# A change to a kernel

A Trainium2 kernel in raw Bass. Each change is traced through the code before it is run; then its result is given, and at the end why.

## The inputs

From the reference program:

~~~python
D_MODEL = 1024
BATCH = 1
SEQ = 512
DEPTH = 2
DEC_BATCH = 1
DEC_SEQ = 64
PAST_LEN = 1024
CHUNK = 64
HEAD_DIM = 64
A_HEADS = 4
A_WIDTH = A_HEADS * HEAD_DIM
A_BAND_CHUNKS = 8
A_WINDOW = A_BAND_CHUNKS * CHUNK
REL_MAX = 128
REL_SIZE = REL_MAX + CHUNK
B_HEADS = 8
B_WIDTH = B_HEADS * HEAD_DIM
Q_BLOCK = 128
C_GROUPS = 4
C_GROUP_W = 64
C_WIDTH = C_GROUPS * C_GROUP_W
C_CHUNK = 128
N_BRANCH = 3
P_TOTAL = 3 * A_WIDTH + 3 * B_WIDTH + B_HEADS + 2 * C_WIDTH + N_BRANCH * D_MODEL
D_FF = 2752
FFN_RES = 0.5
N_MOD = 9
RMS_EPS = 1e-6
NEG_INF = -1e30
FORGET_BIAS_INIT = 3.0
kernel_name = "hybrid_streaming_encoder_step"
_drawn_inputs = setup_inputs
def setup_inputs(seed: int = 0) -> dict:
    key = jax.random.key(seed)
    ks = jax.random.split(key, 26)
    def nrm(k, shape, s=1.0):
        return jax.random.normal(k, shape, jnp.float32) * s
    a_rows = min(A_WINDOW, PAST_LEN)
    return {
        "x_prompt": nrm(ks[0], (BATCH, SEQ, D_MODEL)),
        "x_sample": nrm(ks[1], (DEC_BATCH, DEC_SEQ, D_MODEL)),
        "c_prompt": nrm(ks[2], (BATCH, D_MODEL)),
        "c_sample": nrm(ks[3], (DEC_BATCH, D_MODEL)),
        "cache_a_k": nrm(ks[4], (DEPTH, DEC_BATCH, a_rows, A_HEADS, HEAD_DIM)),
        "cache_a_v": nrm(ks[5], (DEPTH, DEC_BATCH, a_rows, A_HEADS, HEAD_DIM)),
        "cache_b_k": nrm(ks[6], (DEPTH, DEC_BATCH, PAST_LEN, B_HEADS, HEAD_DIM)),
        "cache_b_v": nrm(ks[7], (DEPTH, DEC_BATCH, PAST_LEN, B_HEADS, HEAD_DIM)),
        "cache_b_logf": jax.nn.log_sigmoid(FORGET_BIAS_INIT + nrm(ks[8], (DEPTH, DEC_BATCH, PAST_LEN, B_HEADS))),
        "w_ada": nrm(ks[9], (DEPTH, D_MODEL, N_MOD * D_MODEL), 0.5 * D_MODEL ** -0.5),
        "b_ada": nrm(ks[10], (DEPTH, N_MOD * D_MODEL), 0.02),
        "norm_g": 1.0 + nrm(ks[11], (DEPTH, 6, D_MODEL), 0.01),
        "ffn_w1": nrm(ks[12], (DEPTH, 2, D_MODEL, 2 * D_FF), D_MODEL ** -0.5),
        "ffn_w2": nrm(ks[13], (DEPTH, 2, D_FF, D_MODEL), D_FF ** -0.5),
        "w_in": nrm(ks[14], (DEPTH, D_MODEL, P_TOTAL), D_MODEL ** -0.5),
        "b_forget": FORGET_BIAS_INIT + nrm(ks[15], (DEPTH, B_HEADS), 0.1),
        "b_gate": nrm(ks[16], (DEPTH, N_BRANCH * D_MODEL), 0.02),
        "a_rel_bias": nrm(ks[17], (DEPTH, A_HEADS, REL_SIZE), 0.5),
        "c_vnorm_g": 1.0 + nrm(ks[18], (DEPTH, C_WIDTH), 0.01),
        "c_spatial_w": nrm(ks[19], (DEPTH, C_GROUPS, C_CHUNK, C_CHUNK), C_CHUNK ** -0.5),
        "c_spatial_b": 1.0 + nrm(ks[20], (DEPTH, C_GROUPS, C_CHUNK), 0.1),
        "w_br_a": nrm(ks[21], (DEPTH, A_WIDTH, D_MODEL), A_WIDTH ** -0.5),
        "w_br_b": nrm(ks[22], (DEPTH, B_WIDTH, D_MODEL), B_WIDTH ** -0.5),
        "w_br_c": nrm(ks[23], (DEPTH, C_WIDTH, D_MODEL), C_WIDTH ** -0.5),
        "w_out": nrm(ks[24], (DEPTH, D_MODEL, D_MODEL), D_MODEL ** -0.5),
    }
def setup_inputs(seed=0):
    import zlib
    import numpy as np
    out = dict(_drawn_inputs(seed))
    spreads = {}
    factors = {'cache_b_logf': 46.388,
     'norm_g': 5.156,
     'b_gate': 8.0,
     'a_rel_bias': 3.011,
     'c_vnorm_g': 22.884,
     'cache_b_v': 3.444,
     'b_forget': 4.128}
    for name, (base, spread) in spreads.items():
        noise = np.random.default_rng([zlib.crc32(name.encode()), seed]).standard_normal(out[name].shape)
        drawn = base * np.exp(spread * noise) if base else spread * noise
        out[name] = jnp.asarray(drawn.astype(out[name].dtype))
    for name, factor in factors.items():
        out[name] = (out[name] * factor).astype(out[name].dtype)
    return out
~~~

## The kernel

This version passes the check below. Parts that the changes do not touch are left out, as marked.

~~~python
import itertools
import numpy as np
import concourse.bass as bass
from concourse import mybir
F32 = mybir.dt.float32
F32R = mybir.dt.float32r
ACT = mybir.ActivationFunctionType
ALU = mybir.AluOpType
AXX = mybir.AxisListType.X
P = 128
D_MODEL = 1024
SEQ = 512
DEC = 64
TOK = SEQ + DEC
HALF = TOK // 2
# ... lines 16 to 24 left out
KD = D_MODEL // P
KF = -(-D_FF // P)
# ... lines 27 to 34 left out
UNITS = 10
TWINS = UNITS // 2
# ... lines 37 to 42 left out
NCONST, NMASK = 2, 3
IDENT, ONES = range(NCONST)
TRI_GT, CAUSAL, TRI_LE = range(NMASK)
SH = 2
XW = 608
# ... lines 48 to 50 left out
CHUNK_TILES = KD
# ... lines 52 to 56 left out
CHUNKS = [("f1a", F1_CHUNKS), ("f2a", KF), ("tri", 3 * (NP + 1)), ("uc", 2), ("gate", 4 * KD), ("out", KD),
          ("f1b", F1_CHUNKS), ("f2b", KF)]
GROUPS = [("f1a", KF - 1, KF - 1), ("f2a", KD // 2, KD // 2), ("tri", 2 * NP + 1, NP + 1), ("uc", 1, 1),
          ("gate", 3 * KD, 3 * KD), ("out", 4, 3), ("f1b", KF - 1, KF - 1), ("f2b", KD // 2, KD // 2)]
# ... lines 61 to 65 left out
ADA_STAGES = [((0, "f1a"), (2, 4, 3)), ((0, "f2a"), (5, 7)), ((0, "gate"), (6,)), ((0, "f1b"), (8, 10, 9)),
              ((0, "f2b"), (11, 13)), ((1, "f1a"), (12, 14, 15)), ((1, "f2a"), (16,)), ((1, "gate"), ()),
              ((1, "f1b"), (17,)), ((1, "f2b"), ())]
AFTER_PAIRS = ((0, "gate"), (1, "f1b"))
def ada_units():
    half, units, at = 0, [], {}
    for stage, mods in ADA_STAGES:
        at[stage] = len(units)
        for part in (0, 1) if mods else ():
            half ^= part
            units += [(stage, half, m * KD + t) for m in mods for t in range(KD)]
    at[None] = len(units)
# ... lines 78 to 95 left out
    at, base = [0] * (len(counts[0]) - 1), {}
    for name, *n in counts:
        base[name] = tuple(at)
        at = [x + y for x, y in zip(at, n)]
    return base, tuple(at)
CHUNK_AT, (CHUNK_N,) = running(CHUNKS)
GROUP_AT, GROUP_N = running(GROUPS)
# ... lines 103 to 107 left out
def f2_count(l, ab, o):
    inside = [u for u in range(KD) if f2_tiles(u)[-1] % CHUNK_TILES != CHUNK_TILES - 1]
    return (2 * l + (ab == "b")) * len(inside) + sum(u <= o for u in inside)
BOTH = (0, 1)
# ... lines 112 to 118 stand in the diff
OUT_HALVED = (KD - 3, KD - 2, KD - 1)
OUT_PIECES = [(o, BOTH) for o in range(KD - 3)] + [(o, (b,)) for b in BOTH for o in OUT_HALVED]
PIECES = (F2_PIECES, OUT_PIECES, F2_PIECES)
PIECE_AT = (0, len(F2_PIECES), len(F2_PIECES) + len(OUT_PIECES))
N_PIECES = sum(len(x) for x in PIECES)
# ... lines 124 to 127 left out
H_GROUPS = ((0, 1), (1, 2), (2, 4), (4, 6), (6, 8))
OUT_H = ((0, 4), (4, 6), (6, 8))
def pieces(j, b=None):
# ... lines 131 to 139 stand in the diff
    return slice(b * HALF, (b + 1) * HALF)
def moving(b):
    return columns(0) if b == 0 else slice(HALF, TOK + SH)
# ... lines 143 to 147 left out
def f2_chunks_begun(o):
    return (o + 1) * KF // CHUNK_TILES - o * KF // CHUNK_TILES
class Signal:
    def __init__(self, nc, name, per_layer, slots=0, step=1):
        self.sem = nc.alloc_semaphore(name)
        self.per_layer, self.slots, self.step = per_layer, slots, step
    def done(self, l, n):
        return (l * self.per_layer + n + 1) * self.step + self.slots
# ... lines 156 to 158 left out
SAMPLE = 1
SU = 2 * SAMPLE
S_PART = 4
# ... lines 162 to 173 stand in the diff
    return out
def taken_at(st, part):
    done, end = STAGE_ENDS[st - 1] if st else LEAD, st * TRI + (part + 1) * KD
    for step, n in enumerate(stage_work(st)):
        done += n
        if done >= end:
            at = step - len(HEAD_WORK)
            unit = HEAD_UNITS[step] if at < 0 else 2 + 2 * (at // 4) + (0, 1, 1, 2)[at % 4]
            return min(UNITS - 1, unit + (part == 1))
# ... lines 183 to 193 left out
def sample_blocks(part, cached):
    blocks = [(b, P) for b in range(cached // P)] + [(cached // P, DEC)]
    return blocks[:S_PART] if part == 0 else blocks[S_PART:]
def last_segment(st):
    return min(st + 1, B_PAIRS) * SEGS_B + max(0, st + 1 - B_PAIRS) * SEGS_A - 1
SOFTMAXES = [u for u in range(UNITS) if u != SU + 1]
# ... lines 200 to 202 left out
def last_user(u):
    n = SOFTMAXES.index(u) - PROBS
    v = SOFTMAXES[n] + (SOFTMAXES[n] == SU)
    return v if n >= 0 else v - UNITS
def build_program(nc, ins, outs):
# ... lines 208 to 223 left out
    acc_y = sb("acc_y", [P, XW], at=xl_at)
    sq = sb("sq", [P, 2, XW], at=xl_at + 2 * XW * 4)
# ... lines 226 to 238 left out
    const = sb("const", [P, NCONST, P])
# ... lines 240 to 249 left out
    hid_hi = sb("hid_hi", [P, KF, TOK], F32R, at=big)
    hid_lo = sb("hid_lo", [P, KF - 1, TOK], F32R, at=big + KF * TOK * 4)
# ... lines 252 to 254 left out
    sq_h = sb("sq_h", [P, KD, TOK], at=big + 5 * TOK * 4)
    sq_in = sb("sq_in", [P, KD, XW], at=xl_at)
# ... lines 257 to 274 left out
    at = [att]
# ... lines 276 to 308 left out
    ps = nc.alloc_psum_tensor("ps", [P, 8, 512], F32)
    pair = [ps[:, 2 * p:2 * p + 2, 0:HALF] for p in range(4)]
    sum_y = [ps[:, bank, 0:HALF] for bank in (4, 7)]
# ... lines 312 to 326 left out
    S = lambda *a, **k: Signal(nc, *a, **k)
# ... lines 328 to 330 left out
    chunk_done = S("chunk_done", 0)
    acc_free = [S(f"acc_free{s}", GROUP_N[s], 1) for s in (0, 1)]
# ... lines 333 to 361 left out
    sq_ready = S("sq_ready", N_PIECES)
    z_half = S("z_half", 3)
    y_added = S("y_added", N_PIECES, 2)
    sum_y_ready = S("sum_y_ready", 6)
# ... lines 366 to 371 left out
    sq_h_ready = S("sq_h_ready", 6 * KD)
# ... lines 373 to 433 left out
    def x_index(n, b, k):
        return (n * 2 + b) * KD + k
# ... lines 436 to 438 left out
        at = (l * N_MOD + 3 * n) * KD
# ... lines 440 to 448 left out
    def _(sp):
# ... lines 450 to 455 left out
        def first_ada(m, half):
            part = 2 * m + half
            sp.dma_start(ada_first[:, part, :, :], ins["ada_first"][part * KD:(part + 1) * KD, :, :]
                         .rearrange("k p n -> p k n")).then_inc(first_full[part].sem, 16)
        def row_of(name, index):
            return ins[name][index:index + 1, :, :].rearrange("a p n -> (a p) n")
        def mixer_inputs(l):
            sp.wait_ge(ada_used.sem, ada_used.done(0, ADA_ENDS[l, "f2a"] - 1))
# ... lines 464 to 484 left out
        for l in range(DEPTH):
# ... lines 486 to 510 left out
            for i in range(KF):
                load(l, "f2b", i, ins["f2"], l * 2 * KF + KF + i)
                if i == TAIL_AT:
                    exchange_tail(l, 1)
        for b in BOTH:
            for k0, k1 in OUT_H:
                sp.wait_ge(h_ready.sem, h_ready.done(DEPTH - 1, h_index(2, b, k1 - 1)))
                sp.dma_start(outs["h"][:, k0:k1, columns(b)], h[:, k0:k1, columns(b)]).then_inc(out_h.sem, 16)
    @block.tensor
    def _(pe):
        credits(pe, [prob_turned, o_summed])
        mm, turn_in = nc.tensor.matmul, nc.tensor.transpose
        def split_tile(out, c, t, hi, lo, cols, first, last, halves=BOTH):
            s = c % SLOTS
            wh, wl = w_hi[:, s, t * P:(t + 1) * P], w_lo[:, s, t * P:(t + 1) * P]
            for n, (w, xx) in enumerate(((wh, hi), (wh, lo), (wl, hi))):
                for b in halves[::-1] if n == 1 else halves:
                    width = cols(b).stop - cols(b).start
                    r = mm(ps[:, 2 * out + b, 0:width], w, xx[:, cols(b)],
                           start=first and n == 0, stop=last and n == 2)
            return r
        def tail_tile(out, c, t, halves):
            s, k = c % SLOTS, KF - 1
            for w in (w_hi, w_lo):
                for b in halves:
                    r = mm(ps[:, 2 * out + b, 0:HALF], w[:, s, t * P:(t + 1) * P], hid_hi[:, k, columns(b)],
                           start=False, stop=w is w_lo)
            return r
        def chunk_ready(c):
            pe.wait_ge(lo_ready.sem, lo_ready.done(0, c))
        def pair_free(l, ph, p, i):
            pe.wait_ge(acc_free[p].sem, acc_free[p].free(l, GROUP_AT[ph][p] + i))
        def whole_chunk(l, ph, i, p, group, hi, lo, cols, gate=None):
            c = chunk(l, ph, i)
            chunk_ready(c)
            pair_free(l, ph, p, group)
            for t in range(KD):
                if gate is not None:
                    gate(t)
                r = split_tile(p, c, t, hi[:, t, :], lo[:, t, :], cols, t == 0, t == KD - 1)
            r.then_inc(chunk_done.sem, 1)
        def x_half(l, ph, s, k, b):
            return split_tile(s, chunk(l, ph, s), k, x_hi[:, k, :], x_lo[:, k, :], moving, k == 0, k == KD - 1, (b,))
# ... lines 554 to 565 stand in the diff
            for b in BOTH:
                r = mm(pair[3][:, b, :], const[:, ONES, :], sq_h[:, 0, columns(b)], start=True, stop=True)
            r.then_inc(sum_h_ready.sem, 1)
        def x_tiles(l, ph, n, b, group, ks):
            for k in ks:
                pe.wait_ge(x_ready.sem, x_ready.done(l, x_index(n, b, k)))
                for s in group:
                    r = x_half(l, ph, s, k, b)
                    if b and k == KD - 1:
                        r.then_inc(chunk_done.sem, 1)
        def first_group(l, ph, n):
            j = (l, n - 1) if n else (l - 1, 2)
            for s in (0, 1):
                chunk_ready(chunk(l, ph, s))
            x_tiles(l, ph, n, 0, (0, 1), (0, 1))
# ... lines 581 to 600 stand in the diff
            chunk_ready(chunk(0, "f1a", 2))
            x_tiles(*at, 0, (2,), (0, 1, 2, 3))
            x_tiles(*at, 0, (0, 1, 2), (4, 5))
            first_ada(2)
# ... lines 605 to 623 stand in the diff
            for b in BOTH:
                r = mm(start_ps[:, b, :], const[:, ONES, :], start_bands[:, columns(b)], start=True, stop=True)
            r.then_inc(start_stat.sem, 1)
        def first_ada(i):
# ... lines 628 to 630 left out
            for k in range(KD):
                for j in range(4):
                    r = mm(first_ps[i][32 * j:32 * j + 32, :], cond_s[:, 2 * k:2 * k + 32],
                           ada_first[:, 2 * m + half, k, j * P:(j + 1) * P], start=k == 0, stop=k == KD - 1)
            r.then_inc(first_used.sem, 1)
        def ada_turn_in(i):
            pe.wait_ge(ada_copied.sem, ada_copied.done(0, i))
            turn_in(first_turn[i], ada_sum[:, i % 2, :], const[:, IDENT, :]).then_inc(ada_turned.sem, 1)
        def ffn(l, ab, n):
# ... lines 640 to 650 left out
                    whole_chunk(l, ph, 2 * i + 1, 1, i, x_hi, x_lo, moving)
                if i == 2 and (l or n):
                    pe.wait_ge(norm_made.sem, norm_made.done(*((l, n - 1) if n else (l - 1, 2))))
# ... lines 654 to 660 stand in the diff
                        chunk_ready(c)
# ... lines 662 to 677 stand in the diff
                    if b == 0 and (t % CHUNK_TILES == 0 or k == 0):
                        chunk_ready(c)
# ... lines 680 to 695 stand in the diff
                            gate=(lambda t: pe.wait_ge(prod_lo.sem, prod_lo.done(l, KF + t))) if i == 0 else None)
            for b in BOTH:
                for i in OUT_HALVED:
                    c, (p, group) = chunk(l, "out", i), y_pair(1, i)
                    if b == 0:
                        chunk_ready(c)
                        if p < 2:
                            pair_free(l, "out", p, group)
                    for k in range(KD):
                        if b and i == KD - 3 and k == 5:
                            sum_of_y(l, 1, 0)
                        r = split_tile(p, c, k, m_hi[:, k, :], m_lo[:, k, :], columns, k == 0, k == KD - 1, (b,))
# ... lines 708 to 718 left out
        def project_tile(l, T, j):
            g, k = j // KD, j % KD
            c, p = chunk(l, "tri", 3 * T + g), g % 2
            if k == 0:
                chunk_ready(c)
                pair_free(l, "tri", p, T if p else 2 * T - 1 + g // 2)
            r = split_tile(p, c, k, x_hi[:, k, :], x_lo[:, k, :], moving, k == 0, k == KD - 1)
            if k == KD - 1:
                r.then_inc(chunk_done.sem, 1)
        def project_more(l, ph, j):
            s, k = j // KD, j % KD
            c = chunk(l, ph, s)
            if k == 0:
                chunk_ready(c)
                pair_free(l, ph, s, 0)
            r = split_tile(s, c, k, x_hi[:, k, :], x_lo[:, k, :], moving, k == 0, k == KD - 1)
# ... lines 735 to 743 left out
        def before_pairs(l):
# ... lines 745 to 749 left out
            for t in range(NT):
                m = P if t < 4 else DEC
                r = turn_in(ps[0:m, 4, t * 8:t * 8 + 8], nxt[0:8, 2, t * P:t * P + m], const[0:8, IDENT, 0:8])
# ... lines 753 to 791 left out
        def stage(l, st, cached, seg0, work):
# ... lines 793 to 811 left out
            def turn(u):
# ... lines 813 to 816 left out
                if u // 2 == SAMPLE:
                    blocks = sample_blocks(u - SU, cached)
                    if blocks[-1][0] >= 2 * S_PART:
                        pe.wait_ge(o_taken.sem, o_taken.free(l, st * TWINS + SAMPLE))
# ... lines 821 to 855 left out
            pe.wait_ge(o_taken.sem, o_taken.free(l, st * TWINS))
# ... lines 857 to 896 left out
        def merge(l):
            for m in range(KD):
# ... lines 899 to 907 left out
                if m == 0:
                    pe.wait_ge(o_taken.sem, o_taken.done(l, NP * TWINS + 1))
# ... lines 910 to 932 left out
    def _(act):
# ... lines 934 to 936 left out
        def split_hi():
            c = begun[0]
            if c == TOTAL:
                return
            begun[0] += 1
            act.wait_ge(raw_full[c % SLOTS].sem, raw_full[c % SLOTS].done(0, c // SLOTS))
            copy(w_hi[:, c % SLOTS, :], w_in[:, c % SLOTS, :]).then_inc(hi_ready.sem, 1)
        def chunk_over(l, ph, i):
            act.wait_ge(chunk_done.sem, chunk_done.done(0, chunk(l, ph, i)))
        def ffn_up(l, ab):
# ... lines 947 to 958 left out
            for i in range(KF - 1):
# ... lines 960 to 963 left out
                else:
                    split_hi()
                    act.wait_ge(acc_free[0].sem, acc_free[0].done(l, GROUP_AT[ph][0] + i - 1))
# ... lines 967 to 970 left out
                copy(hid_hi[:, i, :], hid[:, i, :]).then_inc(prod_hi.sem, 1)
# ... lines 972 to 978 left out
            copy(hid_hi[:, KF - 1, :], tail_hid[:, :]).then_inc(prod_hi.sem, 1)
        def first_raw(l, ab):
            ph = "f1" + ab
            for s, dst in ((1, hid[:, 0, :]), (0, sil[:, 0, :]), (2, sil[:, 1, :])):
# ... lines 983 to 985 left out
                r.then_inc(acc_free[s].sem if s < 2 else alt_taken.sem, 1)
                if s == 1 and (l or ab == "b"):
                    take_bands(*((l, 1) if ab == "b" else (l - 1, 2)))
        def take_bands(l, j):
            act.wait_ge(bands_ready.sem, bands_ready.done(l, j))
            A(two(sq_h[:, 0, :]), pair[3], ACT.Copy, scale=1.0 / BAND).then_inc(bands_taken.sem, 1)
# ... lines 992 to 996 left out
        def evict(l, j, p):
            o, halves = PIECES[j][p]
            n, out = PIECE_AT[j] + p, y_pair(j, o)[0]
            act.wait_ge(y_added.sem, y_added.free(l, n))
            if halves == BOTH:
                A(two(sq[:, n % 2, 0:TOK]), pair[out], ACT.Square).then_inc(sq_ready.sem, 1)
            else:
                A(sq[:, n % 2, columns(halves[0])], pair[out][:, halves[0], :], ACT.Square).then_inc(sq_ready.sem, 1)
# ... lines 1005 to 1007 left out
            if 1 in halves:
                if out < 2:
                    r.then_inc(acc_free[out].sem, 1)
            elif o == KD - 1:
                r.then_inc(z_half.sem, 1)
        def estimate(l, j, b):
            act.wait_ge(sum_y_ready.sem, sum_y_ready.done(l, 2 * j + b))
            A(rms[:, EST, columns(b)], sum_y[b], ACT.Ln, scale=1.0 / D_MODEL, bias=eps_t[:, 0:1])
            act.drain()
            A(rms[:, EST, columns(b)], rms[:, EST, columns(b)], ACT.Exp, scale=-0.5).then_inc(est_ready.sem, 1)
# ... lines 1018 to 1021 left out
        def square_h(l, j, b, k):
            A(sq_h[:, k, columns(b)], h[:, k, columns(b)], ACT.Square).then_inc(sq_h_ready.sem, 1)
# ... lines 1024 to 1096 left out
        def start_bands_out():
            for k in range(KD // 2):
                A(sq_in[:, k, 0:TOK], h[:, k, :], ACT.Square).then_inc(start_sq.sem, 1)
            act.preload_act_table_set("natural_log_exp_and_others")
            act.wait_ge(start_summed.sem, start_summed.done(0, 0))
            A(two(start_bands[:, :]), start_ps, ACT.Copy, scale=1.0 / BAND).then_inc(start_taken.sem, 1)
# ... lines 1103 to 1107 left out
        def before_pairs(l):
            for s in range(3):
# ... lines 1110 to 1112 left out
                if s < 2:
                    r.then_inc(acc_free[s].sem, 1)
# ... lines 1115 to 1159 left out
        def stage(l, st, cached, seg0, o_tile, last):
# ... lines 1161 to 1171 left out
            def take_turned(u):
# ... lines 1173 to 1175 left out
                act.wait_ge(o_summed.sem, o_summed.free(l, st * TWINS + u // 2))
# ... lines 1177 to 1188 left out
            def take_o(pair_no):
                _, i, m, _, _, _ = unit_shape(2 * pair_no, cached)
                n = st * TWINS + pair_no
# ... lines 1192 to 1195 left out
            for u in range(UNITS):
# ... lines 1197 to 1201 left out
                if 1 < u < UNITS - 2:
# ... lines 1203 to 1205 left out
                if u in (3, 6):
                    split_hi()
                if last and u == UNITS - 3:
# ... lines 1209 to 1213 left out
            take_o(TWINS - 1)
        def merge(l):
            act.preload_act_table(ACT.Sigmoid)
            for m in range(KD):
                g0, g1 = GROUP_AT["gate"]
                for br, (s, group) in enumerate(((0, g0 + 3 * m), (1, g1 + 3 * m), (0, g0 + 3 * m + 1))):
                    if m or br == 2:
                        split_hi()
                    act.wait_ge(acc_free[s].sem, acc_free[s].done(l, group))
                    for g, part in ((0, slice(0, SEQ)), (1, slice(SEQ, TOK))):
                        r = A(sig[:, br, part], sig[:, br, part], ACT.Sigmoid, bias=c_col[:, br, g:g + 1])
                    r.then_inc(sig_ready.sem, 1)
                split_hi()
# ... lines 1227 to 1230 left out
        A(cond_s[:, 0:2 * KD], cond[:, :, :].rearrange("p k g -> p (k g)"), ACT.Silu).then_inc(cond_ready.sem, 1)
        act.wait_ge(c_rows_in.sem, c_rows_in.done(0, 0))
        A(c_rows[:, :], c_rows[:, :], ACT.Silu).then_inc(c_rows_made.sem, 1)
# ... lines 1234 to 1244 stand in the diff
        for k in range(KD):
            make_x(0, 0, 1, k)
        act.wait_ge(ada_added.sem, ada_added.done(0, 3))
        high_shift(0, 0)
        split_hi()
        split_hi()
# ... lines 1251 to 1265 left out
    def _(dve):
        credits(dve, [acc_free[1], y_added, scores_taken, o_taken])
        V = nc.vector
        begun = [0]
        def split_lo():
            c = begun[0]
            if c == TOTAL:
                return
            begun[0] += 1
            s = c % SLOTS
            dve.wait_ge(hi_ready.sem, hi_ready.done(0, c))
            V.tensor_tensor(w_lo[:, s, :], w_in[:, s, :], w_hi[:, s, :], ALU.subtract).then_inc(lo_ready.sem, 1)
# ... lines 1278 to 1293 left out
        def ffn_up(l, ab):
# ... lines 1295 to 1298 left out
            for i in range(KF - 1):
                if i == 0:
                    dve.wait_ge(acc_free[0].sem, acc_free[0].done(l, GROUP_AT[ph][0]))
# ... lines 1302 to 1304 left out
                    dve.wait_ge(acc_free[1].sem, acc_free[1].done(l, GROUP_AT[ph][1]))
# ... lines 1306 to 1308 left out
                    take(hid[:, 1, :], 1, 3).then_inc(acc_free[1].sem, 1)
                elif i == 1:
                    split_lo()
                else:
                    dve.wait_ge(chunk_done.sem, chunk_done.done(0, chunk(l, ph, 2 * i)))
                    take(sil[:, i, :], 0, 2 * (i % 2)).then_inc(acc_free[0].sem, 1)
# ... lines 1315 to 1317 left out
                    take(hid[:, i, :], 1, 2 * (i % 2) + 1).then_inc(acc_free[1].sem, 1)
# ... lines 1319 to 1333 left out
            take(tail_gu[:, :], 0, 2 * (i % 2)).then_inc(acc_free[0].sem, 1)
# ... lines 1335 to 1348 left out
        def add_y(l, j, p):
            o, halves = PIECES[j][p]
            n = PIECE_AT[j] + p
            dve.wait_ge(sq_ready.sem, sq_ready.done(l, n))
            if halves == BOTH:
                total, more = two(acc_y[:, 0:TOK]), two(sq[:, n % 2, 0:TOK])
            else:
                total, more = acc_y[:, columns(halves[0])], sq[:, n % 2, columns(halves[0])]
            if o == 0:
                V.tensor_copy(total, more).then_inc(y_added.sem, 1)
            else:
                dve.wait_ge(y_added.sem, y_added.done(l, n - 1))
                V.tensor_tensor(total, total, more, ALU.add).then_inc(y_added.sem, 1)
# ... lines 1362 to 1364 left out
        def full_tiles(l, j, begin):
# ... lines 1366 to 1369 left out
            for p in pieces(j):
# ... lines 1371 to 1374 left out
                add_y(l, j, p)
# ... lines 1376 to 1384 left out
        def norm_of_y(l, j, b, step):
            cols, n = columns(b), (2 * j + b) * 3 + step
# ... lines 1387 to 1391 left out
            elif step == 1:
                dve.wait_ge(y_norm_step.sem, y_norm_step.done(l, n - 1))
                r = V.scalar_tensor_tensor(out=var, in0=sum_y[b], scalar=D_MODEL * EPS, in1=var, op0=ALU.add,
# ... lines 1395 to 1400 left out
        def norm_of_h(l, j):
            dve.wait_ge(est_h_ready.sem, est_h_ready.done(l, j))
            newton(two(r2[:, :]), two(rms[:, EST, :]), two(rms[:, VAR, :]), pair[3])
            dve.sem_inc(norm_made.sem, 1)
        def scale_z(l, j, b, i):
            k0, k1 = H_GROUPS[i]
            r1 = rms[:, R1:R1 + 1, columns(b)].to_broadcast((P, k1 - k0, HALF))
            if i == 0:
                dve.wait_ge(y_norm_step.sem, y_norm_step.done(l, (2 * j + b) * 3 + 2))
            V.tensor_tensor(z[:, k0:k1, columns(b)], z[:, k0:k1, columns(b)], r1, ALU.mult).then_inc(z_scaled.sem, 1)
        def new_h(l, j, b, i):
            k0, k1 = H_GROUPS[i]
            dve.wait_ge(z_scaled.sem, z_scaled.done(l, h_index(j, b, k0)))
            V.tensor_tensor(h[:, k0:k1, columns(b)], h[:, k0:k1, columns(b)], z[:, k0:k1, columns(b)], ALU.add
                            ).then_inc(h_ready.sem, 1)
        def x_low(l, n, b, k):
            dve.wait_ge(x_high.sem, x_high.done(l, x_index(n, b, k)))
            for _, g, part in spans((b,)):
                r = V.scalar_tensor_tensor(out=x_lo[:, k, part], in0=h[:, k, part],
                                           scalar=pre_scale[:, n, k, g:g + 1], in1=x_hi[:, k, part],
# ... lines 1421 to 1427 stand in the diff
                norm_of_y(l, j, 0, step)
            dve.wait_ge(z_half.sem, z_half.done(l, j))
            if is_last(l, j):
# ... lines 1431 to 1433 left out
                scale_z(l, j, 0, 2)
                new_h(l, j, 0, 1)
                scale_z(l, j, 0, 3)
# ... lines 1437 to 1448 stand in the diff
                scale_z(l, j, 1, 2)
                new_h(l, j, 1, 1)
                scale_z(l, j, 1, 3)
# ... lines 1452 to 1457 left out
            late = pieces(j, 1)
# ... lines 1459 to 1463 left out
            x_low(nl, n, 0, 0)
            new_h(l, j, 0, 2)
            x_low(nl, n, 0, 1)
            for p in late[:-1]:
                add_y(l, j, p)
            split_lo()
            add_y(l, j, late[-1])
            x_low(nl, n, 0, 2)
            scale_z(l, j, 0, 3)
            x_low(nl, n, 0, 3)
            new_h(l, j, 0, 3)
            scale_z(l, j, 0, 4)
            norm_of_y(l, j, 1, 0)
            x_low(nl, n, 0, 4)
            norm_of_y(l, j, 1, 1)
# ... lines 1479 to 1485 stand in the diff
            new_h(l, j, 1, 0)
            x_low(nl, n, 0, 7)
            new_h(l, j, 1, 1)
            scale_z(l, j, 1, 2)
            x_low(nl, n, 1, 0)
            new_h(l, j, 1, 2)
            x_low(nl, n, 1, 1)
            scale_z(l, j, 1, 3)
            x_low(nl, n, 1, 2)
            new_h(l, j, 1, 3)
            x_low(nl, n, 1, 3)
            scale_z(l, j, 1, 4)
            x_low(nl, n, 1, 4)
            new_h(l, j, 1, 4)
            x_low(nl, n, 1, 5)
            x_low(nl, n, 1, 6)
            x_low(nl, n, 1, 7)
            split_lo()
            split_lo()
        def ffn_down(l, ab, j):
            units = f2_units(l, ab)
            def begin(o):
                for _ in range(f2_chunks_begun(o)):
                    split_lo()
# ... lines 1510 to 1512 left out
            if not is_last(l, j):
                split_lo()
                split_lo()
            boundary(l, j)
        def out_down(l):
            full_tiles(l, 1, lambda i: split_lo())
            split_lo()
            split_lo()
# ... lines 1521 to 1524 left out
        def start_squares():
            for k in range(KD // 2, KD):
                V.tensor_tensor(sq_in[:, k, 0:TOK], h[:, k, :], h[:, k, :], ALU.mult).then_inc(start_sq_more.sem, 1)
# ... lines 1528 to 1530 left out
        def ada_add(i):
            m, half = FIRST_PARTS[i]
            dve.wait_ge(ada_turned.sem, ada_turned.done(0, i))
            k0 = m * KD + half * KD // 2
            mine = ada_all[:, k0:k0 + KD // 2, :]
# ... lines 1536 to 1601 left out
        def before_pairs(l):
            norm_of_h(l, 0)
            for group in ((2,), (0, 1)):
                for s in group:
                    dve.wait_ge(*((raw_taken.sem, raw_taken.done(l, 0)) if s == 2 else
                                  (acc_free[s].sem, acc_free[s].done(l, GROUP_AT["tri"][s]))))
# ... lines 1608 to 1613 left out
                dve.sem_inc(nxt_full.sem, len(group))
# ... lines 1615 to 1644 left out
        def take_q(l, T):
# ... lines 1646 to 1649 left out
            V.tensor_scalar(c_col[:, 3, :], shifted(0), HD ** -0.5, None, ALU.mult).then_inc(acc_free[0].sem, 1)
            dve.drain()
            dve.sem_inc(q_scaled.sem, 1)
        def take_k(l, T):
            dve.wait_ge(chunk_done.sem, chunk_done.done(0, chunk(l, "tri", 3 * T + 1)))
            take(nxt[:, 1, :], 1, 4).then_inc(acc_free[1].sem, 1)
            dve.drain()
        def take_v(l, T):
# ... lines 1658 to 1660 left out
            take(nxt[:, 2, :], 0, 5).then_inc(acc_free[0].sem, 1)
            dve.drain()
            dve.sem_inc(v_scaled.sem, 1)
        def take_u(l, c):
# ... lines 1665 to 1667 left out
            take(nxt[:, c, :], c, 6 + c).then_inc(acc_free[c].sem, 1)
# ... lines 1669 to 1683 left out
        def stage(l, st, cached, seg0, o_tile, last):
            base = st * UNITS
            is_b = cached == PAST
            def logits(u):
# ... lines 1688 to 1703 left out
                for k0, k1 in ((0, nk - m), (nk - m, nk)) if is_b and nk > m else ((0, nk),):
                    if not is_b:
                        d = strip[:, hh, 512 - P * i:512 - P * i + nk]
                    elif k0 == nk - m:
# ... lines 1708 to 1710 left out
                    if k0:
                        dve.drain()
                    r = V.tensor_tensor_reduce(prob[:, p, k0:k1], score[hh][:, k0:k1], d, -1.0,
                                               shift if k0 else FAR, ALU.add, ALU.min, shift)
                r.then_inc(scores_taken.sem, 1)
            def sample_logits(p, own, segs):
# ... lines 1717 to 1723 left out
                for e, (k0, k1) in enumerate(segs):
                    dve.wait_ge(scores_ready.sem, scores_ready.done(l, seg0 + segment(SU, e, cached)))
                    if k0:
                        dve.drain()
                    for hh, rows in ((0, slice(0, P)),) if is_b else halves:
                        if not is_b:
                            d = strip[rows, hh, k0 + hh * DEC:k1 + hh * DEC]
                        else:
                            d = own_decay[rows, 0, 0:DEC] if k0 == own else decay_s[rows, k0:k1]
                        shift = row[rows, SHIFT, p:p + 1]
                        r = V.tensor_tensor_reduce(prob[rows, p, k0:k1], score[e % 2][rows, 0:k1 - k0], d, -1.0,
                                                   shift if k0 else FAR, ALU.add, ALU.min, shift)
                    r.then_inc(scores_taken.sem, 1)
            def normalize(u):
                m, nk, p = *unit_shape(u, cached)[2:4], place(u)
                m = P if u == SU else m
                dve.wait_ge(exp_ready.sem, exp_ready.done(l, base + u))
                V.reciprocal(row[0:m, INVERSE, p:p + 1], row[0:m, TOTAL_P, p:p + 1])
                dve.drain()
                V.tensor_scalar(prob[0:m, p, 0:nk], prob[0:m, p, 0:nk], row[0:m, INVERSE, p:p + 1], None, ALU.mult
                                ).then_inc(norm_ready.sem, 2 if u == SU else 1)
            def take_o(pair_no):
                _, i, m, _, _, _ = unit_shape(2 * pair_no, cached)
                n, cols = st * TWINS + pair_no, slice(i * P, i * P + m)
                dve.wait_ge(o_high.sem, o_high.done(l, n + 2 * (n == NP * TWINS - 1)))
# ... lines 1749 to 1752 left out
            else:
                take_u(l, 0)
            split_lo()
# ... lines 1756 to 1762 stand in the diff
                if u and u % 2 == 0:
                    take_o(u // 2 - 1)
                if u == 1:
# ... lines 1766 to 1773 stand in the diff
                    mix_u()
                if last and u == taken_at(st, 1):
                    take_k(l, st + 2)
                if last and u == taken_at(st, 2) - 1:
                    take_v(l, st + 2)
                if last and u == max(UNITS - 3, taken_at(st, 1)):
                    stage_k(l, st + 1)
            if not last:
                for c in (0, 1):
                    dve.wait_ge(o_high.sem, o_high.done(l, NP * TWINS - 1 + c))
                    V.tensor_tensor(o_lo[:, NP + c, :], nxt[:, c, :], o_hi[:, NP + c, :], ALU.subtract
                                    ).then_inc(o_taken.sem, 1)
            take_o(TWINS - 1)
        def merge(l):
            for m in range(KD):
                g0, g1 = GROUP_AT["gate"]
                for br, s in enumerate((0, 1, 0)):
                    if m or br == 2:
                        split_lo()
# ... lines 1793 to 1796 left out
                    V.tensor_tensor(two(sig[:, br, :]), pair[p], two(r2[:, :]), ALU.mult)
                    V.tensor_scalar(c_col[:, br, :], shifted(p), b_gate[:, br, m:m + 1], None, ALU.add
                                    ).then_inc(acc_free[s].sem, 1)
                split_lo()
# ... lines 1801 to 1804 left out
                V.tensor_tensor(two(msum[:, :]), two(sig[:, 0, :]), pair[1], ALU.mult).then_inc(acc_free[1].sem, 1)
                dve.wait_ge(sig_ready.sem, sig_ready.done(l, 3 * m + 1))
                dve.wait_ge(branch_done.sem, branch_done.done(l, 2 * m + 1))
                V.tensor_tensor(two(mtmp[:, :]), two(sig[:, 1, :]), pair[0], ALU.mult).then_inc(acc_free[0].sem, 1)
# ... lines 1809 to 1813 left out
                V.tensor_tensor(two(mtmp[:, :]), two(sig[:, 2, :]), pair[1], ALU.mult).then_inc(acc_free[1].sem, 1)
# ... lines 1815 to 1818 left out
            modulated_all(l, "gate")
        V.memset(c_stat[:, :, :], 1.0)
        V.memset(cond_s[:, :], 0.0)
# ... lines 1822 to 1856 stand in the diff
            ffn_up(l, "a")
            ffn_down(l, "a", 0)
            before_pairs(l)
# ... lines 1860 to 1870 left out
    def _(pool):
# ... lines 1872 to 1919 left out
        def stage(l, st, k_tile, v_tile, after):
# ... lines 1921 to 1928 left out
            pool.wait_ge(o_summed.sem, o_summed.done(l, st * TWINS + SAMPLE))
# ... lines 1930 to 2055 left out
    def sample(t, heads, before=None):
# ... lines 2057 to 2066 left out
~~~

## The check

Each version is built for the chip and then run in the instruction-level simulator with its race detector on. The run must end, and the outputs must be finite and agree with the reference within bounds. A version can fail by a data race, a semaphore race, a deadlock, NaN or inf, wrong values, a read of memory that it has not written, or a refusal by the build. The simulator fills memory that was never written with NaN and refuses most reads of bytes that still belong to an earlier tile.

## Change 1, to the kernel above

~~~diff
--- before.py
+++ after.py
@@ -112,7 +112,7 @@
 F2_PIECES = [(o, BOTH) for o in range(KD - 1)] + [(KD - 1, (0,)), (KD - 1, (1,))]
 BANDS = 4
 BAND = P // BANDS
-LATE_SUMS = {1: (0, BANDS), 5: (1, 0), 7: (1, BANDS)}
+LATE_SUMS = {1: 0, 7: 1}
 BANDS_AT = 2
 TURN_F_AT, TURN_V_AT = KD + 1, KD + 4
 SQUARES = ({3: (0, 1, 2, 3), 5: (4, 5), 7: (6, 7)}, {1: (0, 1), 3: (2, 3), 5: (4, 5), 7: (6, 7)})
@@ -131,9 +131,11 @@
     want = BOTH if b is None else (b,)
     return [p for p, (_, halves) in enumerate(PIECES[j]) if halves == want]
 def y_pair(j, o):
-    if j == 1 and o == KD - 3:
+    if j != 1:
+        return (o + 1) % 2, o // 2
+    if o == KD - 3:
         return 2, 0
-    return o % 2, o // 2 - (j == 1 and o == KD - 1)
+    return o % 2, o // 2 - (o == KD - 1)
 def last_piece(j, b):
     return PIECE_AT[j] + pieces(j, b)[-1]
 def columns(b):
@@ -162,12 +164,12 @@
 LEAD = 11
 STAGE_ENDS = (35, 59, 83, 107, 130, (NP - 1) * TRI + 4 * KD)
 HEAD_WORK = (1, 1, 2, 2, 1, 2, 1, 1)
-WORK = HEAD_WORK + (1, 1, 1, 1) * (TWINS - 1)
+WORK = HEAD_WORK + (1, 1, 1, 0) + (0, 2, 2, 0) * (TWINS - 2)
 HEAD_UNITS = (0, 0, 0, 0, 1, 1, 1, 2)
 def stage_work(st):
     n = STAGE_ENDS[st] - (STAGE_ENDS[st - 1] if st else LEAD)
     out = list(WORK)
-    for at in (11, 19, 23, 15, 5, 3, 2, 22, 18, 14, 10, 7, 6):
+    for at in (17, 21, 14, 5, 3, 2, 22, 18, 10, 7, 6):
         if sum(out) > n:
             out[at] -= 1
     assert sum(out) == n and min(out) >= 0, (st, n, out)
@@ -554,12 +556,20 @@
         def sum_of_y(l, j, b):
             pe.wait_ge(y_added.sem, y_added.done(l, last_piece(j, b)))
             mm(sum_y[b], const[:, ONES, :], acc_y[:, columns(b)], start=True, stop=True).then_inc(sum_y_ready.sem, 1)
-        def bands_of_h(l, j, b, k0):
-            pe.wait_ge(sq_h_ready.sem, sq_h_ready.done(l, x_index(j, b, k0 + BANDS - 1)))
-            for n in range(BANDS):
-                r = mm(pair[3][n * BAND:(n + 1) * BAND, b, :], const[:, ONES, 0:BAND], sq_h[:, k0 + n, columns(b)],
-                       start=k0 == 0, stop=k0 > 0)
-            if b and k0:
+        def last_sum_of_y(l, j):
+            p = last_piece(j, 1)
+            pe.wait_ge(y_added.sem, y_added.done(l, p - 1))
+            mm(sum_y[1], const[:, ONES, :], acc_y[:, columns(1)], start=True, stop=False)
+            pe.wait_ge(sq_ready.sem, sq_ready.done(l, p))
+            mm(sum_y[1], const[:, ONES, :], sq[:, p % 2, columns(1)], start=False, stop=True
+               ).then_inc(sum_y_ready.sem, 1)
+        def bands_of_h(l, j, b):
+            pe.wait_ge(sq_h_ready.sem, sq_h_ready.done(l, x_index(j, b, KD - 1)))
+            for k in range(KD):
+                n = k % BANDS
+                r = mm(pair[3][n * BAND:(n + 1) * BAND, b, :], const[:, ONES, 0:BAND], sq_h[:, k, columns(b)],
+                       start=k < BANDS, stop=k >= BANDS)
+            if b:
                 r.then_inc(bands_ready.sem, 1)
         def sum_of_h(l, j):
             pe.wait_ge(bands_taken.sem, bands_taken.done(l, j))
@@ -581,20 +591,19 @@
             chunk_ready(chunk(l, ph, 2))
             x_tiles(l, ph, n, 0, (2,), (0, 1))
             sum_of_y(*j, 1)
-            x_tiles(l, ph, n, 0, (0, 1, 2), (2, 3, 4, 5))
-            bands_of_h(*j, 0, 0)
-            x_tiles(l, ph, n, 0, (0, 1, 2), (6, 7))
+            x_tiles(l, ph, n, 0, (0, 1, 2), range(2, KD))
             for s in (0, 1):
                 pair_free(l, ph, s, 0)
             for k in range(KD):
                 x_tiles(l, ph, n, 1, (0, 1, 2), (k,))
                 if k in LATE_SUMS:
-                    bands_of_h(*j, *LATE_SUMS[k])
+                    bands_of_h(*j, LATE_SUMS[k])
         def very_first_group():
             at = (0, "f1a", 0)
             for s in (0, 1):
                 chunk_ready(chunk(0, "f1a", s))
-            x_tiles(*at, 0, (0, 1), (0, 1, 2))
+                x_tiles(*at, 0, (s,), (0, 1))
+            x_tiles(*at, 0, (0, 1), (2,))
             first_ada(1)
             x_tiles(*at, 0, (0, 1), (3,))
             ada_turn_in(1)
@@ -605,19 +614,20 @@
             x_tiles(*at, 0, (0, 1, 2), (6,))
             ada_turn_in(2)
             first_ada(3)
-            x_tiles(*at, 0, (0,), (7,))
+            x_tiles(*at, 0, (0, 1), (7,))
             ada_turn_in(3)
-            x_tiles(*at, 0, (1, 2), (7,))
+            x_tiles(*at, 0, (2,), (7,))
             pe.wait_ge(start_shift.sem, start_shift.done(0, 0))
-            x_tiles(*at, 1, (0, 1, 2), range(KD))
+            x_tiles(*at, 1, (0, 1, 2), range(KD - 1))
+            x_tiles(*at, 1, (1, 0, 2), (KD - 1,))
         def start_squares():
-            for k0 in (0, BANDS):
-                made = start_sq_more if k0 else start_sq
-                pe.wait_ge(made.sem, made.done(0, BANDS - 1))
+            for part in (0, 1):
+                pe.wait_ge(start_sq.sem, start_sq.done(0, 2 * part + 1))
+                pe.wait_ge(start_sq_more.sem, start_sq_more.done(0, 2 * part + 1))
                 for b in BOTH:
-                    for n in range(BANDS):
+                    for n, k in enumerate((2 * part, 2 * part + 1, KD // 2 + 2 * part, KD // 2 + 2 * part + 1)):
                         r = mm(start_ps[n * BAND:(n + 1) * BAND, b, :], const[:, ONES, 0:BAND],
-                               sq_in[:, k0 + n, columns(b)], start=k0 == 0, stop=k0 > 0)
+                               sq_in[:, k, columns(b)], start=part == 0, stop=part == 1)
             r.then_inc(start_summed.sem, 1)
         def start_sum():
             pe.wait_ge(start_taken.sem, start_taken.done(0, 0))
@@ -654,7 +664,8 @@
             ph = "f2" + ab
             at = 0 if ab == "a" else KF + KD
             for o in range(KD - 1):
-                pair_free(l, ph, o % 2, o // 2)
+                p, group = y_pair(n, o)
+                pair_free(l, ph, p, group)
                 for t in f2_tiles(o):
                     c, k = chunk(l, ph, t // CHUNK_TILES), t - o * KF
                     if t % CHUNK_TILES == 0 or k == 0:
@@ -662,16 +673,17 @@
                     if o == 0:
                         pe.wait_ge(prod_lo.sem, prod_lo.done(l, at + k))
                     if k < KF - 1:
-                        r = split_tile(o % 2, c, t % CHUNK_TILES, hid_hi[:, k, :], hid_lo[:, k, :], columns,
+                        r = split_tile(p, c, t % CHUNK_TILES, hid_hi[:, k, :], hid_lo[:, k, :], columns,
                                        k == 0, False)
                     else:
-                        r = tail_tile(o % 2, c, t % CHUNK_TILES, BOTH)
+                        r = tail_tile(p, c, t % CHUNK_TILES, BOTH)
                     if t % CHUNK_TILES == CHUNK_TILES - 1:
                         r.then_inc(chunk_done.sem, 1)
                     elif k == KF - 1:
                         r.then_inc(f2_done.sem, 1)
             o = KD - 1
-            pair_free(l, ph, o % 2, o // 2)
+            p, group = y_pair(n, o)
+            pair_free(l, ph, p, group)
             for b in BOTH:
                 for t in f2_tiles(o):
                     c, k = chunk(l, ph, t // CHUNK_TILES), t - o * KF
@@ -680,16 +692,16 @@
                     if b and k == 4:
                         sum_of_y(l, n, 0)
                     if k < KF - 1:
-                        r = split_tile(o % 2, c, t % CHUNK_TILES, hid_hi[:, k, :], hid_lo[:, k, :], columns,
+                        r = split_tile(p, c, t % CHUNK_TILES, hid_hi[:, k, :], hid_lo[:, k, :], columns,
                                        k == 0, False, (b,))
                     else:
-                        r = tail_tile(o % 2, c, t % CHUNK_TILES, (b,))
+                        r = tail_tile(p, c, t % CHUNK_TILES, (b,))
                     if b == 0 and k == KF - 1:
                         r.then_inc(y_half.sem, 1)
                     if b and t % CHUNK_TILES == CHUNK_TILES - 1:
                         r.then_inc(chunk_done.sem, 1)
             if is_last(l, n):
-                sum_of_y(l, n, 1)
+                last_sum_of_y(l, n)
         def out_products(l):
             for i in range(KD - 3):
                 whole_chunk(l, "out", i, *y_pair(1, i), m_hi, m_lo, columns,
@@ -1234,11 +1246,12 @@
         act.wait_ge(h_in.sem, h_in.done(0, 0))
         start_bands_out()
         split_hi()
-        split_hi()
         for half in (0, 1):
             act.wait_ge(start_folded.sem, start_folded.done(0, half))
             for k in range(half * KD // 2, (half + 1) * KD // 2):
                 make_x(0, 0, 0, k)
+                if k == 1:
+                    split_hi()
             if half == 0:
                 start_estimate()
                 split_hi()
@@ -1421,7 +1434,8 @@
                                            op0=ALU.mult, op1=ALU.subtract)
             r.then_inc(x_ready.sem, 1)
         def boundary(l, j):
-            last_acc = acc_free[1].done(l, GROUP_AT[("f2a", "out", "f2b")[j]][1] + y_pair(j, KD - 1)[1])
+            out, group = y_pair(j, KD - 1)
+            last_acc = acc_free[out].done(l, GROUP_AT[("f2a", "out", "f2b")[j]][out] + group)
             for p in pieces(j, 0):
                 add_y(l, j, p)
             for step in range(3):
@@ -1437,12 +1451,10 @@
                 new_h(l, j, 0, 2)
                 scale_z(l, j, 0, 4)
                 new_h(l, j, 0, 3)
-                for p in pieces(j, 1):
-                    add_y(l, j, p)
                 new_h(l, j, 0, 4)
                 for step in range(3):
                     norm_of_y(l, j, 1, step)
-                dve.wait_ge(acc_free[1].sem, last_acc)
+                dve.wait_ge(acc_free[out].sem, last_acc)
                 scale_z(l, j, 1, 0)
                 scale_z(l, j, 1, 1)
                 new_h(l, j, 1, 0)
@@ -1479,7 +1491,7 @@
             x_low(nl, n, 0, 5)
             norm_of_y(l, j, 1, 2)
             new_h(l, j, 0, 4)
-            dve.wait_ge(acc_free[1].sem, last_acc)
+            dve.wait_ge(acc_free[out].sem, last_acc)
             scale_z(l, j, 1, 0)
             scale_z(l, j, 1, 1)
             x_low(nl, n, 0, 6)
@@ -1756,7 +1768,7 @@
             logits(0)
             logits(1)
             for u in range(UNITS):
-                if u % 2 == 0:
+                if u % 2 == 0 and u < UNITS - 2:
                     normalize(u)
                     if u != SU:
                         normalize(u + 1)
@@ -1766,8 +1778,12 @@
                     logits(SU)
                 elif 1 < u < UNITS - 2:
                     logits(u + 2)
+                if u == UNITS - 3:
+                    normalize(UNITS - 2)
                 if u in (4, 7):
                     split_lo()
+                if u == UNITS - 3:
+                    normalize(UNITS - 1)
                 if not last and u == taken_at(st, 1):
                     take_u(l, 1)
                 if not last and u == UNITS - 4:
@@ -1822,35 +1838,41 @@
         V.memset(eps_t[:, :], EPS)
         dve.drain()
         dve.sem_inc(eps_ready.sem, 1)
-        dve.wait_ge(start_in.sem, start_in.done(0, 1))
         dve.wait_ge(h_in.sem, h_in.done(0, 0))
         start_squares()
+        dve.wait_ge(start_in.sem, start_in.done(0, 1))
         ada_copy(0)
-        split_lo()
         ada_add(0)
         dve.wait_ge(small_in.sem, small_in.done(0, 0))
         fold_first(0)
         split_lo()
-        for k in range(KD // 2):
-            x_low(0, 0, 0, k)
+        x_low(0, 0, 0, 0)
+        x_low(0, 0, 0, 1)
+        split_lo()
+        x_low(0, 0, 0, 2)
+        x_low(0, 0, 0, 3)
         start_rms()
+        split_lo()
         ada_copy(1)
-        split_lo()
         ada_add(1)
         fold_first(1)
         for k in range(KD // 2, KD):
             x_low(0, 0, 0, k)
         ada_copy(2)
-        for k in range(KD // 2):
-            x_low(0, 0, 1, k)
+        x_low(0, 0, 1, 0)
+        x_low(0, 0, 1, 1)
         ada_add(2)
-        for k in range(KD // 2, KD):
-            x_low(0, 0, 1, k)
+        x_low(0, 0, 1, 2)
+        x_low(0, 0, 1, 3)
         ada_copy(3)
+        x_low(0, 0, 1, 4)
         ada_add(3)
+        x_low(0, 0, 1, 5)
         low_shift(0, 0, 1)
         dve.drain()
         dve.sem_inc(start_shift.sem, 1)
+        x_low(0, 0, 1, 6)
+        x_low(0, 0, 1, 7)
         split_lo()
         split_lo()
         for l in range(DEPTH):
~~~

### Trace

1. Hunks in order.
   - `LATE_SUMS` becomes `{1: 0, 7: 1}`, and `bands_of_h` does all eight tiles of a half at once (pair 3, banks 6/7).
   - `y_pair` swaps pairs 0 and 1 for j != 1.
   - `WORK` and the removal list redistribute projection tiles.
   - `last_sum_of_y` is new: bank 7, reading `acc_y` and `sq`, waiting on `y_added` and `sq_ready`.
   - `first_group` joins its half-0 x tile calls and `very_first_group` reorders x tiles. The last trip runs `(1, 0, 2)`, which touches `chunk_done`.
   - `start_squares` on PE pairs ACT's and DVE's squares differently.
   - `ffn` on PE takes its pair from `y_pair`.
   - ACT's second start split moves after `make_x` k = 1.
   - `boundary` waits on `acc_free[out]`, and its last form loses `add_y` of the late piece.
   - In DVE's stage, `normalize(8)` and `normalize(9)` move to u = 7.
   - DVE's start is reordered, with `start_shift` raised before the last two `x_low`.

2. Pair swap. For j = 0, 2, o = 0..7 gives pairs 1,0,1,0,1,0,1,0 with groups 0,0,1,1,2,2,3,3. Each pair gets groups 0..3, matching `("f2a", KD // 2, KD // 2)`. PE calls `pair_free(l, ph, p, group)`, and `evict` takes its pair from `y_pair` and increments `acc_free[out]` when 1 is in the halves. The last piece is now pair 0 group 3, and `boundary` waits on `acc_free[0].done(l, GROUP_AT[..][0] + 3)`. For j = 1, o = 7 still gives (1, 2), inside its 3 groups. The counts agree.

3. Can the next group's b = 0 tiles overwrite pair 0 too early? They write banks 0 and 2 before `pair_free`. Bank 0 last held o = 7 half 0. ACT raises `z_half` after evicting it, and DVE waits `z_half` before making the new h, x and `x_ready`. Bank 2 held o = 6, evicted earlier on ACT's FIFO queue. Half 1 of o = 7 is in bank 1, written next only after `for s in (0, 1): pair_free(l, ph, s, 0)`. ACT may read bank 1 while PE writes bank 0, but these are different banks. This closes.

4. `bands_of_h`. For k = 0..3, start is true on partition groups 0, 32, 64, 96; for k = 4..7 the matmuls accumulate there. The Trainium skill's PSUM page says a start clears the bits of the bank in the written quadrants only, so the four groups do not disturb each other. For b = 0 it now runs in LATE_SUMS k = 1, the place where the old code already waited for index `k0 + BANDS - 1 = 7`; b = 1 keeps k = 7. No wait became earlier. Bank 7's readers of `sum_y[1]` finish before half 1's x exists. Closed.

5. `last_sum_of_y`. `PIECE_AT` is (0, 9, 20), so p = 28. `y_added.done(l, 27)` covers piece 26, the last writer of `acc_y[:, columns(1)]`. Piece 28 is squared into `sq[:, 28 % 2, columns(1)]`, the slot `evict` uses, and `sq_ready.done(l, 28)` guards it. Start then accumulate in bank 7 gives acc + sq. Is the dropped add needed elsewhere? `evict` of 28 needs only `y_added` for 26, and no later piece exists. DVE's dropped `sq_ready` wait protected nothing of z: `dve.wait_ge(acc_free[out].sem, last_acc)` still precedes `scale_z(l, j, 1, 0)`. Both operands are declared like the `acc_y` used before.

6. `stage_work`. The new WORK has 24 entries summing to 11 + 3 + 12 = 26. With NP = 6 and TRI = 24 the stage needs are 24, 24, 24, 24, 23, 22. Removals at 17, 21, then 14, then 5 reach each sum, and entries stay at 1 or more there. The assertion holds.

7. `taken_at`, relative to the stage's start. Stages 0..4: 11 → 12, 13, 15, 17, 18, 20, 21, 22, 23, 24, 25, 25, 25, 27, 29, 29, 29, 30, 32, ..., with stage 4 one less from step 14. Part 2 (24) comes at step 9, unit 3. Both equal the old values. In stages 0..3 tile 32 is still completed at step 18 and tile 33 moves from step 20 to 21; in stage 4 tile 32 moves from step 20 to 21. In stage 5 the start is 10 and part 1 is reached at step 3 again. Tile 24 moves from step 12 to 13 and tile 25 stays at step 13. Could DVE's or ACT's splits wait on a tile that now comes too late? Splits stand at u = 3/4 and 6/7, and step 13 maps to unit 5. The split at 6/7 needs the chunk ending at tile 16; no split in the stage needs the one ending at tile 24. No cycle is visible.

8. Moved `normalize`. At u = 7, `logits(9)` is issued first, then `normalize(8)`, the split, `normalize(9)`. The `exp_ready` waits therefore follow DVE's own `logits` for both units. `norm_ready` keeps order 8, 9. `take_o(3)` at u = 8 stays after both, as before. `stage_k(l, st + 1)` now comes after them. Could ACT's exp of 8 or 9 wait on `stage_k`? ACT's lines are left out, but `stage_k` prepares stage st + 1, and no printed line gives it a consumer inside this stage.

9. Start squares. Part 0 waits for two squares from each engine and reads k = 0, 1, 4, 5. Part 1 waits for `done(0, 3)` and reads 2, 3, 6, 7. Each quadrant starts once and accumulates once, and all eight tiles are counted before `start_sum`. x_lo shares bytes with `sq_in`. `x_low` waits `x_high`, and ACT reached it after `start_summed`. DVE's `start_squares` needs only h, so waiting `start_in` afterwards is sufficient before `ada_copy(0)`.

10. Start splits. ACT: one, one after k = 1, one after `start_estimate`, then two. DVE: after `fold_first(0)`, after `x_low` 1, after `start_rms`, then two. Both have five. DVE's second waits for ACT's, which needs the load of chunk 1 and `start_folded` 0, already raised by the fold. PE reads chunk 1 only after `chunk_ready` inside the s loop. `ada_copy(1)` needs PE's `first_ada(1)`, before which PE needs chunks 0, 1 and x 0..2, all earlier on DVE. No cycle.

11. `start_shift` early. `low_shift` and `dve.drain()` precede the increment. x tiles 6 and 7 of half 1 still have their own `x_ready` waits. ACT's `high_shift` follows its `make_x` calls and needs `ada_added` 3, raised by `ada_add(3)` before `low_shift`. Closed.

12. The `(1, 0, 2)` order is the delicate one. `chunk_done` reaches 1 when chunk 1 ends, not chunk 0. Who can be misled? A waiter for chunk 0 alone: ACT's take of s = 0, or reuse of chunk 0's slot. `first_raw` handles s = 1 first. Its wait is left out; a `chunk_over` for chunk 1 needs count 2, which PE reaches only after s = 0's last matmul, since matmuls complete in program order. For the slot: DVE splits two next chunks before `boundary` while the last f2 tile holds chunks 19, 20, 21 past `sum_of_y(l, n, 0)`, so there are at least 5 slots and the start's five splits reuse none. The load for a sixth writes only `w_in`, whose split readers preceded chunk 0's matmuls. Its `split_hi` would have to precede `first_raw` to hit `w_hi` slot 0 early. The lines fixing this (947 to 958) are left out; DVE's printed `ffn_up` splits first at i = 0, after its waits on `acc_free[0]` and `acc_free[1]`.

13. Weighing. No printed line shows a fault. The riskiest accesses are the chunk order in `very_first_group`, covered by ACT taking s = 1 first, and `sq` read by PE, closed by `pe.wait_ge(sq_ready.sem, sq_ready.done(l, p))`. A residual risk remains in ACT's unprinted order against `stage_k` and the sixth split. The forecast is a pass.

Correction to step 4: the half-0 bands wait keeps its old place because the key 1 of `LATE_SUMS` is unchanged.

Verdict before the run: it passes the check (chance of passing: 80 in 100).

### Result

The version failed with a data race.

~~~text
RaceCondition: Single-core race (core 0)
WRITE(w_raw_60) without proper synchronization with prior op READ(w_lo_59) which is PE instruction #291, but this WRITE is only synchronized with PE instructions through #288. The current op is SDMA packets on HWDGE queue of SP (qSPDynamicHW) engines 0,1,2,3,4,5,6,7,8,9,10,11,12,13,14,15 (#14 on engine 0).
Prior Instruction I-1283 :  PE Matmult out=[dt.float32@ps_set+512:[[4096, 128], [1, 290]]] in=[dt.float32r@x_hi_50_set+4544:[[4864, 128], [1, 290]], dt.float32r@w_lo_59_set+896:[[5120, 128], [1, 128]]] start_tensor_calc=False stop_tensor_calc=True tile_size=(128, 128) tile_position=(0, 0)  update:S[chunk_done]++1
Current Instruction I-138 :  SP DMACopy wait:S[chunk_done]>=1 out=[dt.float32@w_raw_60_set:[[5120, 128], [1, 1024]]] in=[dt.float32@in_f1_set+655360:[[1024, 128], [1, 1024]]] queue=qSPDynamicHW mode=Copy oob_is_err=True cce_op=AluOpType.bypass single_packet=False ant_dge_precooked=True  update:S[raw_full0]+=16
Prior Instruction Traceback:
  File 
~~~

## Trying a fix

SP's load of source chunk 5 (655360 / 131072) writes slot 0 (5 % 5) of `w_raw` after `chunk_done` >= 1. PE #291 still reads `w_lo` +896 (slot 0, k = 7) with `x_hi` +4544 (k = 7, half 1), writing bank 1: the last product of chunk 0. The message treats the two weight buffers as overlapping. `chunk_done` counts in chunk order, but the new `(1, 0, 2)` makes chunk 1 finish at #288 and raise 1; chunk 0's three matmuls #289 to #291 follow. Step 12 saw this order but wrongly dismissed the load. The first increment must come from chunk 0, so the last trip takes `(0, 1, 2)`. A stricter wait would alter the shared count rule. The printed `first_group` loops and piece loops already finish chunks in order. The traceback is cut.

~~~diff
--- before.py
+++ after.py
@@ -620,5 +620,5 @@
             pe.wait_ge(start_shift.sem, start_shift.done(0, 0))
             x_tiles(*at, 1, (0, 1, 2), range(KD - 1))
-            x_tiles(*at, 1, (1, 0, 2), (KD - 1,))
+            x_tiles(*at, 1, (0, 1, 2), (KD - 1,))
         def start_squares():
             for part in (0, 1):
~~~

The first increment again follows chunk 0's #291-type last matmul, so a wait for 1 covers every read of slot 0, and 2 and 3 follow for chunks 1 and 2. Totals and the banks written stay the same, and no new wait is added, so no new deadlock arises. What remains is a fault that the early stop hid: the moved `normalize`, the shifted projection tiles or `last_sum_of_y` meeting left-out lines. A pass is likely. Chance of passing: 86 in 100.

The patched version passed the check.

The pass confirms that restoring chunk order on the last trip closes the reported race and that nothing hidden behind it fails the check; the patched version was not run on a chip. It cures the fault without added waits. It gives up chunk 1's end ahead of chunk 0's. Leaving chunk 1's last matmul without an increment and giving chunk 0's an increment of 2 could keep that order.

## Why change 1 failed

The code's counting decides the case: in one counter, count n + 1 stands for chunk n, whichever matmul raises it. Before the change, `very_first_group` took `(0, 1, 2)` on every trip of half 1, the only half that raises `chunk_done`, and the Trainium skill's TensorE page says matmuls complete in program order.

On a chip nothing orders the load against the three matmuls either, so weights could be overwritten silently. DMA start-up latency may hide it, but that is no guarantee; not run.

The trace in hindsight. Step 12 closed the matter with "The load for a sixth writes only `w_in`, whose split readers preceded chunk 0's matmuls". That the load's target shares no bytes with `w_lo` was assumed, and it is false: the message sets the load's write against a read of `w_lo`. The declarations of these buffers are left out.

The printed code was enough for doubt even without the alias. `split_hi` waits only on `raw_full`, and `split_lo` only on `hi_ready`; neither waits for PE. So nothing inside the two split functions protects `w_hi` and `w_lo` of a reused slot. What remains is the load's wait for the old chunk's end, and any PE wait that happens to stand earlier in ACT's or DVE's own queue. For chunk 0 the load's count is 1, which the new order gave away.

Step 12 leaned on `split_hi` coming after `first_raw`, but the lines that would settle this (947 to 958) are left out, and a wait in ACT's queue does not hold back the load. Step 13's remark that the chunk order is "covered by ACT taking s = 1 first" covers only the PSUM takes, not the weight slots.

To carry over. When a change reorders work whose ends share one counting semaphore, check each waiter that reads count n + 1 as "item n is done", including the loads that reuse buffers. Where the splits that fill a slot have no wait on its reader, take the load's wait as the slot's protection unless an earlier wait in their own queue is shown to cover it. Where the load is issued from another queue, such a wait covers the load itself only where the load in turn waits on something ordered after it.
